# A change to a kernel

A Trainium2 kernel in Tile. Each change is traced through the code before it is run; then its result is given, and at the end why.

## The inputs

From the reference program:

~~~python
D_MODEL = 1024
BATCH = 1
SEQ = 256
DEPTH = 2
HEAD_DIM = 64
EPS = 1e-6
SWA_Q_HEADS = 8
SWA_KV_HEADS = 2
SWA_GROUP = SWA_Q_HEADS // SWA_KV_HEADS
WINDOW = 128
BLOCK = 128
SWA_WIDTH = SWA_Q_HEADS * HEAD_DIM
KV_WIDTH = SWA_KV_HEADS * HEAD_DIM
SSM_WIDTH = D_MODEL // 2
SSM_GROUP_CH = 16
SSM_GROUPS = SSM_WIDTH // SSM_GROUP_CH
SSM_STATE = 64
DT_MIN = 0.001
DT_MAX = 0.1
EVEN_IN = SWA_WIDTH + 2 * KV_WIDTH + SSM_WIDTH
EVEN_MIX = SWA_WIDTH + SSM_WIDTH
SB_HEADS = D_MODEL // HEAD_DIM
SB_WIDTH = SB_HEADS * HEAD_DIM
SB_BLOCK = 128
D_FF = -(-8 * D_MODEL // (3 * 256)) * 256
N_EVEN = (DEPTH + 1) // 2
N_ODD = DEPTH // 2
DEPTH_2 = 1
M_HEADS = 4
M_HEAD_DIM = 128
M_WIDTH = M_HEADS * M_HEAD_DIM
CONV_W = 4
CHUNK = 128
A_HEADS = 8
A_HEAD_DIM = 64
A_WIDTH = A_HEADS * A_HEAD_DIM
DIL_PATTERNS = ((128, 1), (512, 4), (2048, 16))
N_BUCKETS = 32
MAX_DISTANCE = 2048
MIX_WIDTH = M_WIDTH + A_WIDTH
IN_COLS = 3 * M_WIDTH + 2 * M_HEADS + 3 * A_WIDTH
PEER_HEADS = 8
def setup_inputs(seed=0):
    out = dict(first_inputs(seed))
    for name, value in second_inputs(seed + 1).items():
        if name != "x":
            out[name + "_2"] = value
    return out
def setup_inputs(seed=0):
    import zlib
    import numpy as np
    out = dict(_drawn_inputs(seed))
    spreads = {}
    factors = {'even_norm': 7.186,
     'q_norm': 8.0,
     'k_norm': 8.0,
     'sinks': 4.777,
     'ssm_a_re': 8.0,
     'ssm_b_re': 3.072,
     'ssm_b_im': 3.118,
     'ssm_c_re': 3.052,
     'ssm_c_im': 3.043,
     'ssm_b_glu': 8.0,
     'odd_norm': 4.078,
     'norm1_g_2': 4.67,
     'conv_b_2': 6.433,
     'ig_b_2': 200.0,
     'mh_norm_g_2': 8.0,
     'skip_m_2': 8.0,
     'qn_g_2': 8.0,
     'kn_g_2': 8.0,
     'norm2_g_2': 8.0,
     'w_query_2': 5.814,
     'sub_keys1_2': 5.986,
     'sub_keys2_2': 5.9,
     'expert_u_2': 6.449,
     'expert_v_2': 5.792}
    for name, (base, spread) in spreads.items():
        noise = np.random.default_rng([zlib.crc32(name.encode()), seed]).standard_normal(out[name].shape)
        drawn = base * np.exp(spread * noise) if base else spread * noise
        out[name] = __import__('jax').numpy.asarray(drawn.astype(out[name].dtype))
    for name, factor in factors.items():
        out[name] = (out[name] * factor).astype(out[name].dtype)
    return out
~~~

## The kernel

This version passes the check below. Parts that the changes do not touch are left out, as marked.

~~~python
import math
from contextlib import ExitStack
import numpy as np
import concourse.bass as bass
import concourse.tile as tile
from concourse import mybir
from concourse._compat import with_exitstack
F32 = mybir.dt.float32
F32R = mybir.dt.float32r
BF16 = mybir.dt.bfloat16
I32 = mybir.dt.int32
U32 = mybir.dt.uint32
AF = mybir.ActivationFunctionType
OP = mybir.AluOpType
AX = mybir.AxisListType
# ... lines 16 to 21 left out
for _n, _w in (("a_re", 16), ("a_im", 16), ("ldt", 16), ("b_re", 256), ("b_im", 256), ("c_re", 256), ("c_im", 256),
# ... lines 23 to 35 left out
for _n, _w in (("q_norm", 64), ("k_norm", 64), ("sinks", 8), ("qn", 512), ("kn", 512), ("mh", 512), ("skip", 512)):
# ... lines 37 to 40 left out
LC = 4
# ... lines 42 to 45 left out
def tile_kernel(ctx: ExitStack, tc: tile.TileContext, x, w, eu, ev, pp, cst, rows, ifb, wif, bias, wqk, subk, out, stage=99, dbg=None):
# ... lines 47 to 49 left out
    V = nc.vector
    G = nc.gpsimd
    T = nc.tensor
    S = nc.sync
    def act(o, i, f, **k):
        return A.activation(o, i, f, **k)
    def cp(o, i):
        return A.activation(o, i, AF.Copy)
    def tt(o, a, b, op, e=None):
        return (e or V).tensor_tensor(o, a, b, op=op)
    def mul(o, a, b, e=None):
        return tt(o, a, b, OP.mult, e)
    def add(o, a, b, e=None):
        return tt(o, a, b, OP.add, e)
    def sub(o, a, b, e=None):
        return tt(o, a, b, OP.subtract, e)
# ... lines 66 to 68 left out
        return (e or V).tensor_scalar(o, a, s1, s2, op0=op0, op1=op1)
    def stt(o, a, s, b, op0, op1, **k):
        return V.scalar_tensor_tensor(o, a, s, b, op0=op0, op1=op1, **k)
    consts = ctx.enter_context(tc.tile_pool(name="consts", bufs=1))
    acts = ctx.enter_context(tc.tile_pool(name="acts", bufs=1))
    ring = ctx.enter_context(tc.tile_pool(name="ring", bufs=1))
# ... lines 75 to 78 left out
    class Stream:
# ... lines 80 to 83 left out
        def prefetch(self):
            self.ahead.append(self.load())
# ... lines 86 to 88 left out
            r = self.pool.tile([128, 1024], F32, name="raw", tag="raw", bufs=self.nraw)
# ... lines 90 to 105 left out
    wk = p1.enter_context(tc.tile_pool(name="wk", bufs=1))
    xt = [wk.tile([128, 1024], F32, name=f"x{j}") for j in range(2)]
# ... lines 108 to 129 left out
    W = Stream(w, ring, 4, "w", 3)
    bfp = lambda n: bfc[:, n * 128:(n + 1) * 128]
    bfc = wk.tile([128, 384], BF16, name="bfc")
    swab = wk.tile([128, 256], BF16, name="swab")
    ones = wk.tile([128, 128], F32, name="ones")
    ifb_t = wk.tile([4, 2], F32, name="ifb_t")
    def late_consts():
# ... lines 137 to 139 left out
        for n_, k_ in ((1, "mstrict"), (2, "mincl")):
            V.tensor_copy(bfp(n_), load_c(k_, wk, tag="ctmp", bufs=1))
        V.tensor_copy(swab, load_c("swa", wk, tag="ctmp", bufs=1))
    def rsqrt(y, v, n, nm, pool=wk, e=G):
        u = pool.tile([128, n], F32, name=nm + "u", tag="rs_u%d" % n, bufs=2)
        ts(y.bitcast(I32), v.bitcast(I32), -0.5, float(0x5F3759DF), OP.mult, OP.add, e)
        for _ in range(3):
# ... lines 147 to 156 left out
    def prep(gain, acc=None):
        gi = GAINS.index(gain)
        ss = wk.tile([128, 4], F32, name="nss", tag="nss", bufs=2)
        pb = [bank() for _ in range(4)]
# ... lines 161 to 168 left out
        for k in range(8):
            p = pb[k // 2][:, (k % 2) * 256:(k % 2 + 1) * 256]
            gk = gcol[:, gi, k:k + 1]
            act(xh[:, k], p, AF.Copy, scale=gk)
        for k in range(8):
            p = pb[k // 2][:, (k % 2) * 256:(k % 2 + 1) * 256]
            stt(xl[:, k], p, gcol[:, gi, k:k + 1], xh[:, k].bitcast(F32), OP.mult, OP.subtract)
        for j in range(2):
            for hf in range(2):
                sq = wk.tile([128, 512], F32, name="nsq", tag="nsq", bufs=1)
                act(sq, xt[j][:, hf * 512:(hf + 1) * 512], AF.Square, accum_out=ss[:, 2 * j + hf:2 * j + hf + 1])
        v = wk.tile([128, 2], F32, name="nv", tag="nv", bufs=2)
        s3 = ss.rearrange("p (j h) -> p j h", h=2)
        add(v, s3[:, :, 0], s3[:, :, 1], G)
        ts(v, v, 1.0 / 1024, EPS, OP.mult, OP.add, e=G)
        r = wk.tile([128, 2], F32, name="nr", tag="nr", bufs=2)
        rsqrt(r, v, 2, "n", wk)
        return r
    last_dg = [None]
    def rows_of(r):
        dg = wk.tile([128, 2, 128], F32, name="ndg", tag="ndg", bufs=1)
        for j in range(2):
            last_dg[0] = ts(dg[:, j], ident, r[:, j:j + 1], None, OP.mult, e=G)
        p = bank()
        T.matmul(p[:, 0:256], ones, dg.rearrange("p j t -> p (j t)"), start=True, stop=True)
        rb = wk.tile([128, 256], F32, name="nrb", tag="nrb", bufs=1)
        cp(rb, p[:, 0:256])
        return rb
    def mm_ws(p, hi, lo, off, kn, rh, rl, stride=128):
        seq = ((hi, rh), (lo, rh), (hi, rl))
        for a, (l, r) in enumerate(seq):
            for k in range(kn):
                T.matmul(p, l[:, off + k * stride:off + k * stride + 128], r[:, k, :],
                         start=(a == 0 and k == 0), stop=(a == 2 and k == kn - 1))
# ... lines 203 to 206 left out
    def xs_block(n=512, tag="mm"):
        ps = [bank(tag), bank(tag)]
        per = 1024 // n
        for u in range(8 // per):
            hi, lo = W.next()
# ... lines 212 to 218 left out
    def out_accum():
        return [[bank("acc", 4) for _ in range(2)] for _ in range(2)]
    def out_chunk(acc, oh, ol, first, last):
        out_chunks(acc, [(oh, ol)], first, last)
    def out_chunks(acc, os, first, last):
        ws = [W.next() for _ in os]
# ... lines 225 to 234 left out
    def even_layer(_):
        es = ExitStack()
        sb = es.enter_context(tc.tile_pool(name="sb", bufs=1))
        at = st = sb
        ppb = st.tile([128, 1024], F32, name="ppb", tag="ppb")
        dbt = sb.tile([128, 8], F32, name="dbt")
        u4 = sb.tile([128, 16, 4, 64], F32, name="u4")
        G.memset(u4[:, :, 0:3, :], 0.0)
        bcd = [st.tile([128, 16, LC, 2, 16], F32, name="bcd%d" % i, tag="bcd%d" % i) for i in range(2)]
        for i in range(2):
            G.memset(bcd[i], 0.0)
        clr = sb.tile([128, 2, 16, LC, 2, 16], F32, name="clr")
        G.memset(clr, 0.0)
        cbd = sb.tile([128, 2, 16, 2, 16], F32, name="cbd", tag="sc", bufs=1)
        G.memset(cbd, 0.0)
# ... lines 250 to 253 left out
        def exp_f32(o, x_):
# ... lines 255 to 257 left out
            ts(r_, x_, -87.0, 87.0, OP.max, OP.min)
# ... lines 259 to 274 left out
        ts(ki, ai, 1.0 / (2 * math.pi), None, OP.mult)
        V.tensor_copy(kf, ki)
        C1, C2 = 6.28125, 0.00193500518798828125
        C3 = 2 * math.pi - C1 - C2
# ... lines 279 to 281 left out
        ts(tmp, rr, math.pi, -2 * math.pi, OP.is_gt, OP.mult)
        add(rr, rr, tmp)
        ts(tmp, rr, -math.pi, 2 * math.pi, OP.is_lt, OP.mult)
# ... lines 285 to 288 left out
        act(sh, rr, AF.Sin, scale=0.5)
        mul(sh, sh, sh)
        ts(cs, sh, -2.0, 1.0, OP.mult, OP.add)
        def cmul(orr, oii, ar_, ai_, br_, bi_, shape, e=None):
            n_ = int(np.prod(shape[1:]))
            if e is G:
                b_ = st.tile([128, 4, 512], F32, name="cmG", tag="cmG")
# ... lines 296 to 298 left out
            if len(shape) == 3:
                t = [t_.rearrange("p (s q) -> p s q", s=shape[1]) for t_ in t]
            t1, t2, t3, t4 = t
            mul(t1, ar_, br_, e)
            mul(t2, ai_, bi_, e)
            mul(t3, ar_, bi_, e)
            mul(t4, ai_, br_, e)
            sub(orr, t1, t2, e)
            add(oii, t3, t4, e)
        mul(rho, mag, mag)
        mul(rho, rho, rho)
        pr = st.tile([128, 16, LC + 1], F32, name="pr")
        pi = st.tile([128, 16, LC + 1], F32, name="pi")
        G.memset(pr[:, :, 0:1], 1.0)
        G.memset(pi[:, :, 0:1], 0.0)
        mul(pr[:, :, 1], mag, cs)
        mul(pi[:, :, 1], mag, sn)
        for n in (1, 2):
            b3 = lambda t: t[:, :, n:n + 1].to_broadcast([128, 16, n])
            cmul(pr[:, :, n + 1:2 * n + 1], pi[:, :, n + 1:2 * n + 1], pr[:, :, 1:n + 1], pi[:, :, 1:n + 1],
                 b3(pr), b3(pi), [128, 16, n])
        lm1, den, wr, wi, t0, t1 = (t16(n) for n in ("lm1", "den", "wr", "wi", "t0", "t1"))
        lre, lim = pr[:, :, 1], pi[:, :, 1]
        ts(lm1, lre, -1.0, None, OP.add)
        mul(t0, a_re, a_re)
        mul(t1, a_im, a_im)
        add(den, t0, t1)
        V.reciprocal(den, den)
        mul(t0, lm1, a_re)
        mul(t1, lim, a_im)
        add(t0, t0, t1)
        mul(wr, t0, den)
        t2, t3 = t16("t2"), t16("t3")
        mul(t2, lim, a_re)
        mul(t3, lm1, a_im)
        sub(t2, t2, t3)
        mul(wi, t2, den)
        W.prefetch()
        r = prep("even_norm")
        uP = sb.tile([128, 4, LC, 64], F32, name="uP")
        tc_ = lambda t: t.rearrange("p (c t) -> p t c", t=LC)
        pu = []
        for m in range(4):
            hi, lo = W.next()
            p = bank()
            mm_ws(p[:, :256], hi, lo, 0, 8, xh, xl)
            pu.append(p)
            if m == 0:
                continue
            if m == 1:
                rb = rows_of(r)
            for i in ((0, 1) if m == 1 else (m,)):
                mul(uP[:, i], tc_(pu[i][:, :256]), tc_(rb))
            if m == 1:
                S.dma_start(ppb, pp[:, PP["b_re"][0]:PP["c_im"][1]])
                S.dma_start(dbt, pp[:, PP["d"][0]:PP["bglu"][1]])
        dump("u", uP)
        ud = dram.tile([512, 256], F32, name="ud")
        S.dma_start(ud.rearrange("(m q) t -> q m t", m=4), uP.rearrange("q m t c -> q m (t c)"))
        uds = ud.rearrange("(s q) t -> q s t", q=32)
        for d_ in range(LC):
            (S if d_ % 2 else A).dma_start(u4[d_ * 32:(d_ + 1) * 32, :, d_:LC].rearrange("q s t c -> q s (t c)"),
                                           uds[:, :, 0:256 - 64 * d_])
        with tc.issue_after(last_dg[0].ins):
            ec = sb.tile([128, 16, 64], F32, name="ec")
            es_ = sb.tile([128, 16, 64], F32, name="es")
            zr, zi = cs, sn
            for n in range(2):
                nr, ni = t16("zr%d" % n), t16("zi%d" % n)
                cmul(nr, ni, zr, zi, zr, zi, [128, 16], G)
                zr, zi = nr, ni
            G.memset(ec[:, :, 0:1], 1.0)
            G.memset(es_[:, :, 0:1], 0.0)
            n = 1
            while n < 64:
                bz = lambda t: t[:, :, None].to_broadcast([128, 16, n])
                cmul(ec[:, :, n:2 * n], es_[:, :, n:2 * n], ec[:, :, 0:n], es_[:, :, 0:n], bz(zr), bz(zi), [128, 16, n], G)
                if n < 32:
                    nr, ni = t16("zr%d" % (10 + n)), t16("zi%d" % (10 + n))
                    cmul(nr, ni, zr, zi, zr, zi, [128, 16], G)
# ... lines 379 to 384 stand in the diff
        qn_g, kn_g, sk = row_small("q_norm"), row_small("k_norm"), row_small("sinks")
        mul(kn_g, qn_g, kn_g)
        b_re, b_im, c_re, c_im = (ppb[:, i * 256:(i + 1) * 256].rearrange("p (s q) -> p s q", s=16) for i in range(4))
        bbt = st.tile([128, 2, 16, 16], F32, name="bbt", tag="bbt")
        bbr, bbi = bbt[:, 0], bbt[:, 1]
        bc = lambda t: t[:, :, None].to_broadcast([128, 16, 16])
        cmul(bbr, bbi, bc(wr), bc(wi), b_re, b_im, [128, 16, 16])
        cneg = st.tile([128, 16, 16], F32, name="cneg")
        ts(cneg, c_im, -1.0, None, OP.mult)
        def outer(outs, j0, terms, tags, e):
            bj = lambda t: t[:, :, j0:j0 + LC, None].to_broadcast([128, 16, LC, 16])
            bm = lambda t: t[:, :, None, :].to_broadcast([128, 16, LC, 16])
            for i, (p1_, m1_, p2_, m2_, op) in enumerate(terms):
                if tags is None:
                    b_ = st.tile([128, 2, 16, LC, 16], F32, name="cmG", tag="cmG")
                    q1, q2 = b_[:, 0], b_[:, 1]
                elif tags == "wk":
                    q1, q2 = (wk.tile([128, 2, 512], F32, name="oqw", tag="nxn", bufs=2).rearrange(
                        "p a (s j q) -> p (a s) j q", j=LC, q=16) for _ in range(2))
                else:
                    q1, q2 = (st.tile([128, 16, LC, 16], F32, name="oq%d" % k, tag="oq%d" % (tags[i] + k)) for k in range(2))
                mul(q1, bj(p1_), bm(m1_), e)
                mul(q2, bj(p2_), bm(m2_), e)
                for h in range(2):
# ... lines 409 to 415 stand in the diff
            G.tensor_copy(cbd[hs, 0, :, h], c_re[hs])
            G.tensor_copy(cbd[hs, 1, :, h], cneg[hs])
        rho_t = sb.tile([128, 16, 64], F32, name="rho_t")
# ... lines 419 to 425 stand in the diff
        return nxt
    def norm_heads(rq, ssv, ssq, r, n, pool, e):
        rbc = lambda t: t[:, :, None].to_broadcast([128, 2, n // 2])
        r2 = pool.tile([128, 2], F32, name="r2")
        mul(r2, r, r, e)
        s3 = ssv.rearrange("p (a b) -> p a b", a=2)
        mul(s3, ssq, rbc(r2), e)
        ts(ssv, ssv, 1.0 / 64, EPS, OP.mult, OP.add, e)
        rsqrt(rq, ssv, n, "q", pool, e)
# ... lines 435 to 445 stand in the diff
        qT = sb.tile([128, 4, 256], F32, name="qT", tag="qT")
        kT = sb.tile([128, 256], F32, name="kT")
        at = [{}, {}]
# ... lines 449 to 460 stand in the diff
            kn = sb.tile([128, 2, 64], F32, name="kn", tag="kn", bufs=2)
            mul(kn, H8(kvp[j][:, 0:128]), rq3[:, j, 8:10, None].to_broadcast([128, 2, 64]))
            mul(kn, kn, kn_g[:, None, :].to_broadcast([128, 2, 64]))
            at[j].update(qn=qn, kn=kn)
        def heads_T(j):
            js = slice(j * 128, (j + 1) * 128)
            qn, kn = at[j]["qn"], at[j]["kn"]
            p = transpose4([qn[:, 2 * i:2 * i + 2].rearrange("p a b -> p (a b)") for i in range(4)], "acc")
            act(qT[:, :, js], p.rearrange("p (c t) -> p c t", c=4), AF.Copy, scale=0.125)
            p = bank("acc")
            T.transpose(p[:, :128], kn.rearrange("p a b -> p (a b)"), ident)
            cp(kT[:, js], p[:, :128])
        def scores(j, b):
            n = 128 * (j + 1)
            js = slice(j * 128, (j + 1) * 128)
            per = 4 // (j + 1)
            pb = [bank("acc") for _ in range(2)]
            for a_ in range(2):
                rr = slice(a_ * 64, (a_ + 1) * 64)
                for i in range(per):
                    o = pb[a_][:, i * n:(i + 1) * n]
                    T.matmul(o, qT[rr, per * b + i, js], kT[rr, :n], start=i == 0, stop=False, skip_group_check=True)
                    T.matmul(o, bfp(0), swab[:, 256 - n:], start=False, stop=True, skip_group_check=True)
            at[j]["pb%d" % b] = pb
        def smax(j, b):
            n, per, pb = 128 * (j + 1), 4 // (j + 1), at[j]["pb%d" % b]
            if b == 0:
                for k, w_ in (("mx", 8), ("nm", 8), ("e8", 8), ("den", 8)):
                    at[j][k] = sb.tile([128, w_], F32, name=k, tag=k + "8", bufs=2)
                at[j]["sc"] = sb.tile([128, 8, 256], F32, name="sc", tag="sc", bufs=1)
            hs = slice(2 * per * b, 2 * per * (b + 1))
            mx, nm, e8 = (at[j][k][:, hs] for k in ("mx", "nm", "e8"))
            for a_ in range(2):
                V.tensor_reduce(mx[:, a_::2], pb[a_][:, 0:per * n].rearrange("p (i s) -> p i s", i=per), axis=AX.X, op=OP.max)
            stt(nm, mx, -1.0, nsk[:, hs], OP.mult, OP.min)
            add(e8, sk[:, hs], nm)
        def exps(j, b):
            n, per, pb = 128 * (j + 1), 4 // (j + 1), at[j]["pb%d" % b]
            for a_ in range(2):
                for i in range(per):
                    h = 2 * (per * b + i) + a_
                    act(at[j]["sc"][:, h, :n], pb[a_][:, i * n:(i + 1) * n], AF.Exp, bias=at[j]["nm"][:, h:h + 1],
                        accum_out=at[j]["den"][:, h:h + 1])
            if b == j:
                act(at[j]["e8"], at[j]["e8"], AF.Exp)
        def recip(j):
            den, e8 = at[j]["den"], at[j]["e8"]
            add(den, den, e8)
# ... lines 509 to 517 stand in the diff
                p = transpose4([at[j]["sc"][:, 4 * q + k, i * 128:(i + 1) * 128] for k in range(4)], "acc")
                cp(pt[:, 4 * q:4 * q + 4], p.rearrange("p (h t) -> p h t", h=4))
            at[j]["pt%d" % i] = pt
        def values(j, i):
            if i == 0:
                at[j]["po"] = bank("acc")
            for a_ in range(2):
                T.matmul(at[j]["po"][a_ * 64:(a_ + 1) * 64].rearrange("p (c t) -> p c t", c=4), v_t[:, i, a_, :],
                         at[j]["pt%d" % i][:, a_::2, :], start=i == 0, stop=i == j)
        def out_split(j):
            js = slice(j * 128, (j + 1) * 128)
            split(oh[:, :, js], ol[:, :, js], at[j]["po"].rearrange("p (c t) -> p c t", c=4))
        bct = [[sb.tile([128, 8, 128], F32, name="bct%d%d" % (i, q), tag="oq%d" % (2 * i + q)) for q in range(2)]
               for i in range(2)]
        def inputs_T(q):
            for i in range(2):
                p = transpose4([bcd[i][:, 4 * q + k].rearrange("p j h q -> p (j h q)") for k in range(4)])
                cp(bct[i][q // 2][:, 4 * (q % 2):4 * (q % 2) + 4, :], p.rearrange("p (s n) -> p s n", s=4))
        sp = [None, None]
        def states(half):
            sp[half] = [bank(), bank()]
            for s8 in range(8):
                for i in range(2):
                    T.matmul(sp[half][i][:, s8 * 64:(s8 + 1) * 64], bct[i][half][:, s8], u4[:, half * 8 + s8, LC - 1],
                             start=True, stop=True)
        kt = sb.tile([128, 16, 32], F32, name="kt", tag="bbt")
        tk = [None]
        def taps():
            p = bank()
            for m in range(4):
                for i in range(2):
                    for q in range(4):
                        T.matmul(p[q * 32:(q + 1) * 32, m * 128:(m + 1) * 128],
                                 cbd[:, i, 4 * m + q].rearrange("p h q -> p (h q)"),
                                 bcd[i][:, 4 * m + q].rearrange("p j h q -> p (j h q)"), start=i == 0, stop=i == 1,
                                 skip_group_check=True)
            tk[0] = sb.tile([128, 4, 128], F32, name="tk", tag="oatt", bufs=2)
            cp(tk[0], p.rearrange("p (m n) -> p m n", m=4))
        def taps_T():
            p = transpose4([tk[0][:, m] for m in range(4)])
            cp(kt, p.rearrange("p (s n) -> p s n", s=16))
        f2 = lambda t: t.rearrange("p s c -> p (s c)")
        hms = [None, None]
        def scan_ops(half):
            sr = slice(half * 8, half * 8 + 8)
# ... lines 563 to 570 stand in the diff
                lambda: mul(g1, s0, ecf),
                lambda: mul(g2, s1, esf),
                lambda: mul(g3, s1, ecf),
                lambda: mul(g4, s0, esf),
                lambda: add(g1, g1, g2),
                lambda: sub(g3, g3, g4),
                lambda: V.tensor_tensor_scan(g2, rhf, g1, 0.0, op0=OP.mult, op1=OP.add),
                lambda: V.tensor_tensor_scan(g4, rhf, g3, 0.0, op0=OP.mult, op1=OP.add),
                lambda: V.memset(hm[:, :, :, 0:1], 0.0),
                lambda: mul(g1, g2, ecf),
                lambda: mul(g3, g4, esf),
                lambda: tt(hm[:, 0, :, 1:64], v8(g1), v8(g3), OP.subtract),
                lambda: mul(g1, g2, esf),
                lambda: mul(g3, g4, ecf),
                lambda: tt(hm[:, 1, :, 1:64], v8(g1), v8(g3), OP.add),
            ]
        def run(ops):
            for f in ops:
                f()
        yb = [None, None]
        def own(mp):
            yb[mp] = bank()
            for m in (2 * mp, 2 * mp + 1):
                for q in range(4):
                    T.matmul(yb[mp][q * 32:(q + 1) * 32, (m % 2) * 256:(m % 2 + 1) * 256], kt[:, 4 * m + q],
                             u4[:, 4 * m + q].rearrange("p t c -> p (t c)"), start=m % 2 == 0, stop=False, skip_group_check=True)
        def carried(mp):
            y4 = yb[mp].rearrange("p (m t c) -> p m t c", m=2, t=LC)
            for m in range(2):
                for t_ in range(LC):
                    for i in range(2):
                        for q in range(4):
                            T.matmul(y4[q * 32:(q + 1) * 32, m, t_],
                                     clr[:, i, mp * 8 + m * 4 + q, t_].rearrange("p h q -> p (h q)"), hms[mp][:, i, m * 4 + q],
                                     start=False, stop=i == 1 and t_ == LC - 1, skip_group_check=True)
        def skip(mp):
            for m in range(2 * mp, 2 * mp + 2):
                stt(yT[:, m], uP[:, m].rearrange("p t c -> p (t c)"), dbt[:, m:m + 1], yb[mp][:, (m % 2) * 256:(m % 2 + 1) * 256],
                    OP.mult, OP.add)
        def gelu(mp):
            m2 = slice(mp * 2, mp * 2 + 2)
            act(yg[:, m2], yT[:, m2], AF.Gelu_apprx_tanh)
            split(yh[:, m2], yl[:, m2], yg[:, m2])
# ... lines 614 to 661 stand in the diff
        yT = sb.tile([128, 4, 256], F32, name="yT", tag="qT")
# ... lines 663 to 669 stand in the diff
        skip(1)
        gelu(1)
        acc = out_accum()
        out_chunk(acc, oh[:, 0], ol[:, 0], True, False)
        W.prefetch()
        out_chunk(acc, oh[:, 1], ol[:, 1], False, False)
        W.prefetch()
        out_chunk(acc, oh[:, 2], ol[:, 2], False, False)
        W.prefetch()
        out_chunk(acc, oh[:, 3], ol[:, 3], False, False)
        os_ = sb.tile([128, 4, 256], F32, name="os", tag="oq0")
        soh = sb.tile([128, 4, 256], F32R, name="soh", tag="oq1")
        sol = sb.tile([128, 4, 256], F32R, name="sol", tag="oq2")
        sg4 = sb.tile([128, 4, 256], F32, name="sg", tag="oq3")
        for m in range(4):
            if m % 2 == 0:
                hi, lo = W.next()
                W.prefetch()
            p = bank()
            mm_ws(p[:, :256], hi, lo, (m % 2) * 512, 4, yh, yl)
            sg = sg4[:, m]
            act(sg, p[:, :256], AF.Sigmoid, bias=dbt[:, 4 + m:5 + m])
            mul(os_[:, m].rearrange("p (c t) -> p t c", t=LC), yg[:, m].rearrange("p (t c) -> p t c", t=LC),
                sg.rearrange("p (t c) -> p t c", t=LC))
            split(soh[:, m], sol[:, m], os_[:, m])
        dump("os", os_)
        out_chunk(acc, soh[:, 0], sol[:, 0], False, False)
        out_chunks(acc, [(soh[:, k], sol[:, k]) for k in range(1, 4)], False, True)
        return acc
    def attn_out(sb, j, sc, v_t, kvof, rd, oh, ol, tag):
        po = bank(tag, 4)
        for i in range(j + 1):
            pt = wk.tile([128, 8, 128], F32, name="pt", tag="nxn", bufs=2)
            for q in range(2):
                p = transpose4([sc[:, 4 * q + k, i * 128:(i + 1) * 128] for k in range(4)], tag)
                cp(pt[:, 4 * q:4 * q + 4], p.rearrange("p (h t) -> p h t", h=4))
            for h in range(8):
                T.matmul(po[:, h * 64:(h + 1) * 64], pt[:, h], v_t[:, i, kvof(h), :], start=(i == 0 and h == 0),
                         stop=(i == j), skip_group_check=True)
        o = sb.tile([128, 8, 64], F32, name="oatt", tag="oatt", bufs=2)
        mul(o, po.rearrange("p (h d) -> p h d", d=64), rd[:, :, None].to_broadcast([128, 8, 64]))
        p = transpose4([o[:, 2 * i:2 * i + 2].rearrange("p a b -> p (a b)") for i in range(4)], tag)
        split(oh[:, :, j * 128:(j + 1) * 128], ol[:, :, j * 128:(j + 1) * 128], p.rearrange("p (c t) -> p c t", c=4))
    def dil_attention(sb, qT, kT, v_t, oh, ol, bias_t, mult_t):
        for j in range(2):
            n = 128 * (j + 1)
            sc = sb.tile([128, 8, 256], F32, name="sc", tag="sc", bufs=1)
            for i in range(4):
                for a in range(2):
                    p = bank("acc", 4)
                    r = slice(a * 64, (a + 1) * 64)
                    T.matmul(p[:, :n], qT[r, i, j * 128:(j + 1) * 128], kT[r, i, :n], start=True, stop=True)
                    stt(sc[:, 2 * i + a, :n], p[:, :n], 0.125, bias_t[:, 2 * i + a, 256 - n:], OP.mult, OP.add)
            nm = sb.tile([128, 8], F32, name="nm", tag="nm", bufs=2)
            V.tensor_reduce(nm, sc[:, :, :n], axis=AX.X, op=OP.max, negate=True)
            den = sb.tile([128, 8], F32, name="den8", tag="den8", bufs=2)
            for h in range(8):
                act(sc[:, h, :n], sc[:, h, :n], AF.Exp, bias=nm[:, h:h + 1])
            mul(sc[:, :, :n], sc[:, :, :n], mult_t[:, None, 256 - n:].to_broadcast([128, 8, n]))
            V.tensor_reduce(den, sc[:, :, :n], axis=AX.X, op=OP.add)
            rd = sb.tile([128, 8], F32, name="rd", tag="rd", bufs=2)
            V.reciprocal(rd, den)
            attn_out(sb, j, sc, v_t, lambda h: h, rd, oh, ol, "acc")
    last_act = [None]
    def use_set(name):
        with tc.issue_after(last_act[0].ins):
            A.preload_act_table_set(name)
    def ffn(r, gain):
        es = ExitStack()
        sb = es.enter_context(tc.tile_pool(name="ff", bufs=1))
        acc = out_accum()
        pend = []
        for f in range(22):
            gh, gl = W.next()
            pg = bank()
            mm_ws(pg[:, :256], gh, gl, 0, 8, xh, xl)
            uh, ul = W.next()
            pu = bank()
            mm_ws(pu[:, :256], uh, ul, 0, 8, xh, xl)
            if f == 0:
                rb = rows_of(r)
            g_ = sb.tile([128, 256], F32, name="fg", tag="fg", bufs=2)
            mul(g_, pg[:, :256], rb)
# ... lines 753 to 755 left out
            last_act[0] = act(sg, g_, AF.Silu)
# ... lines 757 to 765 left out
        W.prefetch()
# ... lines 767 to 769 left out
    def odd_layer(r):
        es = ExitStack()
        sb = es.enter_context(tc.tile_pool(name="sbk", bufs=1))
        use_set("natural_log_exp_and_others")
        negtri, negone = load_c("negtri", sb), load_c("negone", sb)
        v_t = sb.tile([128, 2, 1024], F32, name="ov")
        for blk in range(2):
            ps = xs_block(512)
            for j in range(2):
                act(v_t[:, j, blk * 512:(blk + 1) * 512], ps[j], AF.Copy, scale=r[:, j:j + 1])
        rb = rows_of(r)
        acc = out_accum()
        pend = None
        for c in range(9):
            if c < 8:
                hi, lo = W.next()
# ... lines 786 to 789 left out
                hi, lo = W.next()
                p = bank()
                mm_ws(p[:, :256], hi, lo, 0, 8, xh, xl)
                qT = sb.tile([128, 256], F32, name="oqT", tag="oqT", bufs=2)
                stt(qT, p[:, :256], 0.125, rb, OP.mult, OP.mult)
                ws = []
                for a in range(2):
                    r = slice(a * 64, (a + 1) * 64)
                    z = bank()
                    T.matmul(z[:, 0:256], kT[r, 0:128], qT[r, 0:256], start=True, stop=False, skip_group_check=True)
                    T.matmul(z[:, 256:384], kT[r, 128:256], qT[r, 128:256], start=False, stop=False, skip_group_check=True)
# ... lines 801 to 803 left out
                    act(e, e, AF.Exp, scale=-1.0)
# ... lines 805 to 807 left out
                    for o_ in (0, 256):
                        G.affine_select(spl[:, o_:o_ + 128], spl[:, o_:o_ + 128], pattern=[[1, 128]], compare_op=OP.is_gt,
# ... lines 810 to 818 left out
            if pend is not None:
                cc = c - 1
                po = bank()
                for a in range(2):
                    hc = slice((2 * cc + a) * 64, (2 * cc + a + 1) * 64)
                    o_ = po[a * 64:(a + 1) * 64]
                    T.matmul(o_[:, 0:256], v_t[:, 0, hc], pend[a][:, 0:256], start=True, stop=False, skip_group_check=True)
                    T.matmul(o_[:, 128:256], v_t[:, 1, hc], pend[a][:, 256:384], start=False, stop=True, skip_group_check=True)
# ... lines 827 to 831 left out
        W.prefetch()
# ... lines 833 to 835 left out
    def norm2():
        r = prep("norm2")
        rb = rows_of(r)
        for k in range(8):
            f = wk.tile([128, 256], F32, name="n2", tag="nxn", bufs=2)
# ... lines 841 to 843 left out
    def mix2(r):
        es = ExitStack()
        sb = es.enter_context(tc.tile_pool(name="m2", bufs=1))
# ... lines 847 to 855 left out
        for m in range(4):
            hi, lo = W.next()
# ... lines 858 to 880 left out
        mul(nat, pif[:, 0:16].rearrange("p (j e) -> p j e", j=2), r[:, :, None].to_broadcast([128, 2, 8]))
# ... lines 882 to 891 left out
        act(ab, ab, AF.Exp, scale=-1.0)
        act(ab, ab, AF.Ln, bias=1.0)
        stt(ls, fg, 0.0, ab, OP.min, OP.subtract)
        V.tensor_tensor_scan(bcum, reset, ls, 0.0, op0=OP.mult, op1=OP.add)
# ... lines 896 to 908 left out
        act(em, em, AF.Exp, scale=-1.0)
        act(iw, rM[:, 128:256], AF.Exp, scale=-1.0, bias=m1)
# ... lines 911 to 916 left out
        qT = sb.tile([128, 4, 256], F32, name="mqT")
# ... lines 918 to 920 left out
        for h in range(4):
# ... lines 922 to 924 left out
            cp(qT[:, h], p[:, 0:256])
            act(kT[:, h], p[:, 256:512], AF.Copy, scale=ks)
# ... lines 927 to 929 left out
        act(k0, p.rearrange("p (h d) -> p h d", h=4), AF.Copy, scale=ks)
        mul(k0, k0, col[:, 5, :, None].to_broadcast([128, 4, 128]))
        das = ExitStack()
        da = das.enter_context(tc.tile_pool(name="da", bufs=1))
        bias_t = da.tile([128, 8, 256], F32, name="bias_t")
        S.dma_start(bias_t, bias)
        qn_g, kn_g = (row_b(n, da, S) for n in ("qn", "kn"))
        gqk = qn_g
        mul(gqk, qn_g, kn_g)
        qp = xs_block(512, "acc")
        kp = xs_block(512, "acc")
        ssq = da.tile([128, 2, 16], F32, name="ssq2")
        for j in range(2):
            sq = da.tile([128, 16, 64], F32, name="sq2", tag="sq2", bufs=1)
            act(sq[:, 0:8], qp[j].rearrange("p (h d) -> p h d", d=64), AF.Square)
            act(sq[:, 8:16], kp[j].rearrange("p (h d) -> p h d", d=64), AF.Square)
            V.tensor_reduce(ssq[:, j], sq, axis=AX.X, op=OP.add)
        rq = da.tile([128, 32], F32, name="rq2")
        ssv = da.tile([128, 32], F32, name="ssv2")
        rq3 = norm_heads(rq, ssv, ssq, r, 32, da, V)
        aqT = da.tile([128, 4, 256], F32, name="aqT")
        akT = da.tile([128, 4, 256], F32, name="akT")
        for j in range(2):
            for which, ps, dst in ((0, qp, aqT), (1, kp, akT)):
                qn = da.tile([128, 8, 64], F32, name="qn2", tag="qn2", bufs=2)
                mul(qn, ps[j].rearrange("p (h d) -> p h d", d=64),
                    rq3[:, j, which * 8:which * 8 + 8, None].to_broadcast([128, 8, 64]))
# ... lines 957 to 962 left out
        for j in range(2):
            act(av[:, j], ps[j].rearrange("p (h d) -> p h d", d=64), AF.Copy, scale=r[:, j:j + 1])
# ... lines 965 to 970 left out
        for j in range(2):
            act(vE[:, j, :, 0:128], ps[j].rearrange("p (h d) -> p h d", h=4), AF.Copy, scale=r[:, j:j + 1])
        sz = sb.tile([128, 2, 512], F32, name="sz")
        ps = xs_block(512)
        for j in range(2):
            act(sz[:, j], ps[j], AF.Sigmoid, scale=r[:, j:j + 1])
# ... lines 977 to 989 left out
        for c in range(2):
# ... lines 991 to 1000 left out
            for h in range(4):
                T.matmul(p[:, h * 128:(h + 1) * 128], kT[:, h, t0], qT[:, h, t0], start=True, stop=True)
            mul(D, D, p.rearrange("p (h t) -> p h t", h=4))
            ht = sm.tile([128, 4, 129], F32, name="ht", tag="ht", bufs=2)
            for hp in range(2):
# ... lines 1006 to 1012 left out
                else:
                    pi_ = bank()
                    for a in range(2):
                        h = 2 * hp + a
                        T.matmul(pi_[:, a * 129:(a + 1) * 129], qT[:, h, t0], cst1[:, h], start=True, stop=True)
                    mul(ht[:, 2 * hp:2 * hp + 2], pi_[:, 0:258].rearrange("p (h d) -> p h d", h=2),
                        col[:, 4, 2 * hp:2 * hp + 2, None].to_broadcast([128, 2, 129]))
# ... lines 1020 to 1025 left out
            mul(hn, ht[:, :, 0:128], dn[:, :, None].to_broadcast([128, 4, 128]))
            hsq = sm.tile([128, 4, 128], F32, name="hsq", tag="hsq", bufs=1)
            act(hsq, hn, AF.Square)
            V.tensor_reduce(ssm_[:, c], hsq, axis=AX.X, op=OP.add)
# ... lines 1030 to 1034 left out
        for c in range(2):
# ... lines 1036 to 1038 left out
            mul(hn, hn, hr[:, c * 4:(c + 1) * 4, None].to_broadcast([128, 4, 128]))
# ... lines 1040 to 1049 left out
        acc = out_accum()
# ... lines 1051 to 1066 left out
    if only == 5:
        W.i = 216
        steps = []
    elif only is not None:
        W.i = W_START[only]
# ... lines 1072 to 1093 left out
    p2 = ctx.enter_context(tc.tile_pool(name="p2", bufs=1))
# ... lines 1095 to 1104 left out
    V.tensor_copy(iota4, iota[:, :, None].to_broadcast([128, 128, 4]))
    tv = p2.tile([128, 2, 16, 16], F32, name="tv", tag="gb", bufs=2)
    ti = p2.tile([128, 2, 16, 16], U32, name="ti", tag="gb", bufs=2)
    def q_step(m):
        hi, lo = W.next()
        p = bank()
        mm_ws(p[:, :256], hi, lo, 0, 8, xh, xl)
        qT = p2.tile([128, 256], F32, name="pqT", tag="cand", bufs=2)
        cp(qT, p[:, :256])
        p = bank()
        for j in range(2):
            T.matmul(p[:, j * 128:(j + 1) * 128], qT[:, j * 128:(j + 1) * 128], subk_t[:, m], start=True, stop=True)
        sc = scs[:, m * 256:(m + 1) * 256].rearrange("p (j k) -> p j k", j=2)
        cp(sc, p[:, 0:256].rearrange("p (j k) -> p j k", j=2))
        if "s" in dbg:
            for j in range(2):
                S.dma_start(dbg["s"][j * 128:(j + 1) * 128, m], sc[:, j])
# ... lines 1122 to 1137 left out
    def top_b(j, h):
        v, vc, ic = tv[:, j], st_j[j]["vc"], st_j[j]["ic"]
        cand = p2.tile([128, 16, 16], F32, name="cand", tag="cand", bufs=2)
        add(cand, v[:, 2 * h, :, None].to_broadcast([128, 16, 16]), v[:, 2 * h + 1, None, :].to_broadcast([128, 16, 16]))
        top16(vc[:, h], ic[:, h], cand.rearrange("p a b -> p (a b)"))
    def top_c(j):
        vc, ic = st_j[j]["vc"], st_j[j]["ic"]
        gt = p2.tile([128, 8, 16], F32, name="gt", tag="gt", bufs=1)
        sub(gt, vc, vc[:, :, 0:1].to_broadcast([128, 8, 16]))
        act(gt, gt, AF.Exp)
        gs = p2.tile([128, 8], F32, name="gsum", tag="gsum", bufs=1)
        V.tensor_reduce(gs, gt, axis=AX.X, op=OP.add)
        V.reciprocal(gs, gs)
        mul(gt, gt, gs[:, :, None].to_broadcast([128, 8, 16]))
# ... lines 1152 to 1163 left out
    def top_d(j, i, h):
        d_ = st_j[j]
        oh = p2.tile([128, 16, 16], F32, name="toh", tag="cand", bufs=2)
        tt(oh, d_["qf"][i][:, h, :, None].to_broadcast([128, 16, 16]), iota[:, None, 0:16].to_broadcast([128, 16, 16]), OP.is_equal)
        mul(oh, oh, d_["iF"][:, 2 * h + i, None, :].to_broadcast([128, 16, 16]))
        V.tensor_reduce(d_["e12"][:, i, h], oh, axis=AX.X, op=OP.add)
# ... lines 1170 to 1188 left out
    def gate_step(b, t0, pool):
# ... lines 1190 to 1192 left out
        def tb(i, n):
            return pkT[:, i, t0:t0 + 8].rearrange("p (g t) -> p g t", g=2)[:, :, None, :].to_broadcast([128, 2, n, 4])
        def ib(c, n):
            return iota4[:, c:c + n, :][:, None].to_broadcast([128, 2, n, 4])
# ... lines 1197 to 1241 left out
    acc = out_accum()
# ... lines 1243 to 1301 left out
    I = {k: np.asarray(v) for k, v in I.items()}
# ... lines 1303 to 1384 left out
~~~

## The check

Each version is built for the chip and then run in the instruction-level simulator with its race detector on. The run must end, and the outputs must be finite and agree with the reference within bounds. A version can fail by a data race, a semaphore race, a deadlock, NaN or inf, wrong values, a read of memory that it has not written, or a refusal by the build. The simulator fills memory that was never written with NaN and refuses most reads of bytes that still belong to an earlier tile. Tile gives a tile its slot at its first write; tiles of one tag take their slots in the order in which the code first writes them, while other ready work may be reordered; a deadlock over slots is found when the kernel is built.

## Change 1, to the kernel above

~~~diff
--- before.py
+++ after.py
@@ -379,6 +379,11 @@
                     zr, zi = nr, ni
                 n *= 2
         qp = xs_block(512, "acc")
+        ssq = sb.tile([128, 2, 10], F32, name="ssq")
+        sq = sb.tile([128, 2, 8, 64], F32, name="sq", tag="qT")
+        for j in range(2):
+            act(sq[:, j], qp[j].rearrange("p (h d) -> p h d", d=64), AF.Square)
+            V.tensor_reduce(ssq[:, j, 0:8], sq[:, j], axis=AX.X, op=OP.add)
         kvp = xs_block(256, "acc")
         late_consts()
         row_small = lambda n: row_b(n, sb, S)
@@ -409,7 +414,7 @@
                     hs = slice(h * 64, (h + 1) * 64)
                     tt(outs[i][hs, :, :, h, :], q1[hs], q2[hs], op, e)
         outer(bcd, 0, ((pr, bbr, pi, bbi, OP.subtract), (pr, bbi, pi, bbr, OP.add)), (0, 2), V)
-        clr1 = lambda: outer([clr[:, 1]], 1, ((pr, cneg, pi, c_re, OP.subtract),), "wk", V)
+        clr1 = lambda: outer([clr[:, 1]], 1, ((pr, cneg, pi, c_re, OP.subtract),), None, G)
         clr0 = lambda: outer([clr[:, 0]], 1, ((pr, c_re, pi, cneg, OP.add),), None, G)
         for h in range(2):
             hs = slice(h * 64, (h + 1) * 64)
@@ -419,7 +424,7 @@
         cp(rho_t, rho[:, :, None].to_broadcast([128, 16, 64]))
         G.memset(rho_t[:, :, 0:1], 0.0)
         with tc.manual_schedule(engines={mybir.EngineType.PE, mybir.EngineType.DVE, mybir.EngineType.Activation, mybir.EngineType.Pool}):
-            acc = even_core(sb, r, qp, kvp, kn_g, sk, bcd, cbd, clr, clr0, clr1, u4, uP, ec, es_, rho_t, dbt)
+            acc = even_core(sb, r, qp, kvp, ssq, kn_g, sk, bcd, cbd, clr, clr0, clr1, u4, uP, ec, es_, rho_t, dbt)
         W.prefetch()
         nxt = prep("ffn0", acc)
         es.close()
@@ -435,11 +440,10 @@
         rq3 = rq.rearrange("p (a b) -> p a b", a=2)
         mul(rq3, rq3, rbc(r), e)
         return rq3
-    def even_core(sb, r, qp, kvp, kn_g, sk, bcd, cbd, clr, clr0, clr1, u4, uP, ec, es_, rho_t, dbt):
+    def even_core(sb, r, qp, kvp, ssq, kn_g, sk, bcd, cbd, clr, clr0, clr1, u4, uP, ec, es_, rho_t, dbt):
         H8 = lambda t: t.rearrange("p (h d) -> p h d", d=64)
         oh = sb.tile([128, 4, 256], F32R, name="oh")
         ol = sb.tile([128, 4, 256], F32R, name="ol")
-        ssq = sb.tile([128, 2, 10], F32, name="ssq")
         v_t = sb.tile([128, 2, 2, 64], F32, name="v_t")
         rq = sb.tile([128, 20], F32, name="rq")
         ssv = sb.tile([128, 20], F32, name="ssv")
@@ -449,12 +453,14 @@
         nsk = sb.tile([128, 8], F32, name="nsk")
         wu = sb.tile([128, 8], F32, name="wu")
         ts(nsk, sk, -1.0, None, OP.mult, None, G)
-        def squares(j):
-            sq = sb.tile([128, 10, 64], F32, name="sq", tag="qT")
-            act(sq[:, 0:8], H8(qp[j]), AF.Square)
-            act(sq[:, 8:10], H8(kvp[j][:, 0:128]), AF.Square)
-            act(v_t[:, j], H8(kvp[j][:, 128:256]), AF.Copy, scale=r[:, j:j + 1])
-            V.tensor_reduce(ssq[:, j], sq, axis=AX.X, op=OP.add)
+        def values_in():
+            for j in range(2):
+                act(v_t[:, j], H8(kvp[j][:, 128:256]), AF.Copy, scale=r[:, j:j + 1])
+        def squares_k():
+            for j in range(2):
+                sk_ = sb.tile([128, 2, 64], F32, name="sk_", tag="kn", bufs=2)
+                act(sk_, H8(kvp[j][:, 0:128]), AF.Square)
+                V.tensor_reduce(ssq[:, j, 8:10], sk_, axis=AX.X, op=OP.add)
         def heads(j, rq3):
             qn = sb.tile([128, 8, 64], F32, name="qn", tag="oatt", bufs=2)
             mul(qn, H8(qp[j]), rq3[:, j, 0:8, None].to_broadcast([128, 8, 64]))
@@ -509,9 +515,10 @@
             rd = sb.tile([128, 8], F32, name="rd", tag="rd", bufs=2)
             V.reciprocal(rd, den)
             at[j]["rd"] = rd
-        def scaled(j, i):
-            x_ = at[j]["sc"][:, :, i * 128:(i + 1) * 128]
-            mul(x_, x_, at[j]["rd"][:, :, None].to_broadcast([128, 8, 128]))
+        def scaled(j):
+            n = 128 * (j + 1)
+            for h in range(8):
+                act(at[j]["sc"][:, h, :n], at[j]["sc"][:, h, :n], AF.Copy, scale=at[j]["rd"][:, h:h + 1])
         def probs_T(j, i):
             pt = sb.tile([128, 8, 128], F32, name="pt", tag="oq%d" % (2 + i))
             for q in range(2):
@@ -563,8 +570,12 @@
             ecf, esf, rhf = f2(ec[:, sr]), f2(es_[:, sr]), f2(rho_t[:, sr])
             hm = sb.tile([128, 2, 8, 64], F32, name="hm", tag="oq%d" % half)
             hms[half] = hm
-            g_ = [wk.tile([128, 2, 512], F32, name="g", tag="nxn", bufs=2) for _ in range(2)]
-            g1, g2, g3, g4 = g_[0][:, 0], g_[0][:, 1], g_[1][:, 0], g_[1][:, 1]
+            if half == 0:
+                g_ = [wk.tile([128, 2, 512], F32, name="g", tag="nxn", bufs=2) for _ in range(2)]
+                g1, g2, g3, g4 = g_[0][:, 0], g_[0][:, 1], g_[1][:, 0], g_[1][:, 1]
+            else:
+                g_ = sb.tile([128, 4, 512], F32, name="g", tag="cmG")
+                g1, g2, g3, g4 = (g_[:, k] for k in range(4))
             v8 = lambda t: t.rearrange("p (s c) -> p s c", s=8)[:, :, 0:63]
             s0, s1 = sp[half]
             return [
@@ -614,48 +625,51 @@
         W.prefetch()
         for q in range(4):
             inputs_T(q)
+        squares_k()
+        rq3 = norm_heads(rq, ssv, ssq, r, 20, sb, V)
+        taps()
+        clr0()
         clr1()
-        squares(0)
-        squares(1)
-        rq3 = norm_heads(rq, ssv, ssq, r, 20, sb, G)
-        clr0()
+        values_in()
         states(0)
-        states(1)
-        r0 = scan_ops(0)
-        run(r0[:6])
         heads(0, rq3)
         heads(1, rq3)
         heads_T(0)
-        taps()
         heads_T(1)
         act(wu, sk, AF.Exp)
+        r0 = scan_ops(0)
+        run(r0[:6])
         scores(0, 0)
+        smax(0, 0)
+        states(1)
+        run(r0[6:8])
         scores(1, 0)
+        exps(0, 0)
         taps_T()
-        run(r0[6:8])
-        smax(0, 0)
-        exps(0, 0)
-        own(0)
+        W.prefetch()
+        smax(1, 0)
+        exps(1, 0)
         run(r0[8:])
         recip(0)
-        scaled(0, 0)
-        smax(1, 0)
-        probs_T(0, 0)
-        exps(1, 0)
-        values(0, 0)
+        scaled(0)
+        own(0)
         scores(1, 1)
         smax(1, 1)
+        probs_T(0, 0)
+        values(0, 0)
         exps(1, 1)
+        recip(1)
+        r1 = scan_ops(1)
+        run(r1[:4])
+        scaled(1)
+        W.prefetch()
         out_split(0)
+        run(r1[4:8])
         carried(0)
-        r1 = scan_ops(1)
-        run(r1[:8])
-        recip(1)
-        scaled(1, 0)
+        own(1)
         probs_T(1, 0)
-        scaled(1, 1)
+        probs_T(1, 1)
         values(1, 0)
-        probs_T(1, 1)
         values(1, 1)
         run(r1[8:])
         out_split(1)
@@ -663,7 +677,6 @@
         yg = sb.tile([128, 4, 256], F32, name="yg", tag="bcd0")
         yhl = sb.tile([128, 2, 4, 256], F32R, name="yhl", tag="bcd1")
         yh, yl = yhl[:, 0], yhl[:, 1]
-        own(1)
         carried(1)
         skip(0)
         gelu(0)
~~~

### Trace

1. Hunks in order.
- Hunk 1: `ssq`, and one `sq` [128,2,8,64] (tag "qT"), now written right after `qp`, before `kvp`.
- Hunk 2: `clr1` moves from V with "nxn" scratch to G with "cmG" scratch.
- Hunks 3 and 4: `ssq` is passed into `even_core`.
- Hunk 5: `squares` is split into `values_in` (writes `v_t`) and `squares_k` (`sk_`, tag "kn", bufs=2).
- Hunk 6: `scaled` loses `i` and becomes eight ACT copies with a per-partition scale.
- Hunk 7: the second scan half takes `g` [128,4,512] from "cmG".
- Hunk 8: the core's order is rewritten. `taps` moves ahead of `heads`; `smax(1, 0)` and `exps(1, 0)` move ahead of `recip(0)`; `probs_T(0, 0)` moves behind `scores(1, 1)`.
- Hunk 9: the late `own(1)` is removed, having moved earlier.

2. Hunk 1. Are all 20 columns of `ssq` written before `norm_heads`? The new loop writes `ssq[:, j, 0:8]` for j=0 and 1, and `squares_k` writes `ssq[:, j, 8:10]` for both. `squares_k()` stands before `norm_heads(rq, ssv, ssq, r, 20, sb, V)`. All columns are covered. Tag "qT" is 4 KiB for the new `sq` (2·8·64·4 bytes) and 4 KiB for `qT` (4·256·4 bytes), so there is no growth. The reduce that ends `sq` precedes `heads_T`, the first writer of `qT`.

3. Hunks 2 and 7, tag "cmG". The order of first writes is the `ec`/`es_` scratch, the scratch of `clr0`, the scratch of `clr1`, then `g`. `cmG` is [128,4,512] in `cmul`, 2·16·4·16 = 2048 floats in `outer`, and 2048 in `g`: the same 8 KiB. Pool finishes `clr1` without waiting on the scan. For its slot, V's first write of `g` in `run(r1[:4])` waits only for that. All operands of `clr1` (`pr`, `pi`, `cneg`, `c_re`) are in SBUF, which GpSimd can reach. The scan reads `sp` in PSUM, but on V, and each `mul` that reads it has one PSUM input (`s0` or `s1`) and one SBUF input (`ecf` or `esf`). Legal.

4. Hunk 6. `act(..., AF.Copy, scale=at[j]["rd"][:, h:h + 1])` takes a [128,1] pointer scale, which the page "ScalarE: Activation LUTs" allows. For j=0, n=128; for j=1, n=256. Those are exactly the columns `exps` wrote (`:n`), so nothing unwritten is read.

5. Tag "oatt", bufs=2. `tk` from `taps` is now written first, then the `qn` of `heads(0)`, then the `qn` of `heads(1)`. Does the third tile hang? `tk` is read only in `taps_T`, behind `heads_T(1)` on PE. The other slot frees when `heads_T(0)` has transposed the first `qn`, which needs nothing from `heads(1)`. Its PSUM tiles are tag "acc", where `qp[0]` and `kvp[0]` are finished once `heads(0)` and `values_in` are done. The third tile can take that slot, since slots come from a free pool. No cycle follows.

6. Tag "kn", bufs=2: `sk_` twice, then `kn` twice. Each `sk_` ends at its V reduce, which stands before `heads`. Fine.

7. Tag "sc". The users are `cbd` (read by `taps`), then `sc` for j=0, then `sc` for j=1, through `at[j]["sc"] = sb.tile([128, 8, 256], F32, name="sc", tag="sc", bufs=1)`. The diff does not touch that line, so there is one slot. `cbd` ends at `taps()`, before `exps(0, 0)`, which first writes sc0. That part holds.

8. When does sc0 give its slot up? Its accessors are `exps(0, 0)` (ACT), `scaled(0)` (ACT, in place) and `probs_T(0, 0)` (PE transposes of `at[j]["sc"][:, 4 * q + k, ...]`). The last is `probs_T(0, 0)`.

9. Where does sc1's first write now stand? In `exps(1, 0)`: `act(at[j]["sc"][:, h, :n], ...)`. The new order is `exps(0, 0)`, `taps_T()`, `smax(1, 0)`, `exps(1, 0)`, `run(r0[8:])`, `recip(0)`, `scaled(0)`, `own(0)`, `scores(1, 1)`, `smax(1, 1)`, `probs_T(0, 0)`. In the old order `probs_T(0, 0)` stood directly before `exps(1, 0)`. Now sc1's first write precedes both remaining accessors of sc0.

10. Follow it on ACT. The call sits under `tc.manual_schedule(engines={... Activation ...})`. If ACT keeps the written order, `exps(1, 0)` for h=0 waits for the sc0 slot, while `scaled(0)`, which must come before the slot frees, is queued behind it on the same engine. That is a cycle: sc1 write → sc0 release → `scaled(0)` → sc1 write.

11. Could reordering on ACT escape it? Suppose `recip(0)` and `scaled(0)` ran ahead. `probs_T(0, 0)` still needs an "acc" bank, from a tag of four (`bank("acc", 4)`).
- `scores(0, 0)` holds two until `exps(0, 0)` has read them.
- `scores(1, 0)` holds two until `exps(1, 0)`.
- `scores(1, 1)` is written before `probs_T(0, 0)` and takes the two freed by `exps(0, 0)`; its banks last until `exps(1, 1)`.

All four are then held by j=1 scores. The transpose in `probs_T(0, 0)` waits for `exps(1, 0)`, `exps(1, 0)` waits for the sc slot, and that slot waits for `probs_T(0, 0)`. Tiles of one tag are first written in code order, so `probs_T` cannot overtake `scores(1, 1)`. The second cycle closes without relying on how strict the manual schedule is. The body of `bank` is left out; the count of four rests on `out_accum` and `attn_out`.

12. Remaining places. `own(1)` is now before `run(r1[8:])`; it reads `kt` from `taps_T` and `u4`, both written earlier. `carried(1)` still follows `run(r1[8:])`, which writes the second `hm`. The second `hm`, tag "oq1", is first written in `r1[8:]`, after `inputs_T` and `states(1)` have used `bct`. `probs_T(1, 0)` and `probs_T(1, 1)` share tags "oq2" and "oq3" as before, and the `pt` of j=0 ends at `values(0, 0)`. No further fault was found.

13. Weighing. The single "sc" slot is asked for by `exps(1, 0)` before `scaled(0)` and `probs_T(0, 0)` can release it. The wait is circular on ACT in written order, and through the four "acc" banks in any other order. It is certain on every schedule, and is met before any value is computed, since slot deadlocks are found during the build. The forecast is a deadlock.

Verdict before the run: it deadlocks (chance of passing: 3 in 100).

### Result

The version deadlocked.

~~~text
DeadlockException: Deadlock detected!
Tile sc_1013 (needed by I-1018, InstActivation from kernel.py::55) is waiting for a slot of tag 'sc' (without tag= or offset=, a tile's tag is its name) of pool 'sb' (bufs=1); all of that tag's slots are held by sc_953.
Tile raw_1377 (needed by I-1378, InstDMACopy from kernel.py::90) is waiting for a slot of tag 'raw' (without tag= or offset=, a tile's tag is its name) of pool 'ring' (bufs=4); all of that tag's slots are held by raw_1101, raw_1319, raw_1337, raw_1355.
If the tiles on a line above must be live at the same time, raise bufs= for their tag or give some of them another tag.
  line 1394, in kernel: with tile.TileContext(nc) as tc:
~~~

## Trying a fix

Steps 8 to 11 found this fault: `sc_1013`, needed by ACTIVATE I-1018, is the j=1 tile, and `sc_953` the j=0 tile in the single slot. Both `exps(1, 0)` and `scores(1, 1)` must follow `probs_T(0, 0)`; the `raw_1377` wait is likely downstream.

~~~diff
--- before.py
+++ after.py
@@ -649,13 +649,13 @@
         W.prefetch()
         smax(1, 0)
-        exps(1, 0)
         run(r0[8:])
         recip(0)
         scaled(0)
         own(0)
+        probs_T(0, 0)
+        exps(1, 0)
+        values(0, 0)
         scores(1, 1)
         smax(1, 1)
-        probs_T(0, 0)
-        values(0, 0)
         exps(1, 1)
         recip(1)
~~~

The first j=0 scores free two "acc" banks for the transposes of `probs_T(0, 0)`, which then frees the "sc" slot. `exps(1, 0)` releases two more banks, so `po` and the pair of `scores(1, 1)` fit in four. No memory is added. The remaining risk is a second fault behind the first: the two added prefetches against the left-out `Stream`, or "mm" banks. By the printed calls at most three weights are live, so passing is likely. Chance of passing: 85 in 100.

The patched version passed the check.

The run confirms that the reordering cures the deadlock for the check; it was not run on a chip. The try's "must follow" holds only while "sc" has one slot: a second slot for that tag would be another way out, untried and untested for space; both `cbd` and the tile in `smax` are written with `bufs=1`. The move of `scores(1, 1)` rests on the left-out `bank`, and "at most three weights" on `Stream`. What it gives up is the early `exps(1, 0)` and `scores(1, 1)`; no run tested either move alone.

## Why change 1 failed

A tile's first write waits until its slot is free, so nothing that the slot's release needs may be queued behind that write. The message shows one slot, still held by the j=0 tile. The passing kernel had the same `bufs=1` line; it was protected because `scaled(0, 0)` and `probs_T(0, 0)` stood before `exps(1, 0)`.

On a chip. The build stops while the instructions are being ordered, so no program exists and nothing reaches a chip.

The trace in hindsight. The forecast was right. Steps 8 to 10 decided it: the j=0 tile's last reader, the j=1 tile's first write, and `scaled(0)` queued behind that write on ACT.

Step 10 assumes that ACT keeps the written order under `tc.manual_schedule`, whose body is not printed; the message fits that, but does not state it. Step 11 rests on the left-out body of `bank`. The message names no "acc" tile, so its second cycle stays untested, and with it the "certain on every schedule" of step 13. The patched version moves `scores(1, 1)` as well as `exps(1, 0)`, so its pass does not tell whether the second cycle was real.

The patched version keeps the orders that steps 3, 5, 6 and 12 judged for "cmG", "oatt", "kn" and the "oq" tags, and its pass bears them out. The `raw` wait was not foreseen; it is gone with the first fault, though the patch changes no weight load.

To carry over. When a change interleaves two iterations that share a tag with `bufs=1`, list for that tag the first write of the next tile and the last reader of the previous one, and check that no step leading to that reader is held behind that write: in the order of the writing engine, in the written order of another engine behind an instruction that is itself held up, or through a wait for another tile that is itself held up. A step that is merely written later, on another engine, and neither needs nor is queued there behind anything held up by the write does no harm. Look first at a step moved onto the writing engine.
